# A change to a kernel

A Trainium2 kernel in raw Bass. Each change is traced through the code before it is run; then its result is given, and at the end why.

## The inputs

From the reference program:

~~~python
D_MODEL = 1024
BATCH = 1
SEQ = 256
DEPTH = 1
CHUNK = 64
RET_HEADS = 4
RET_DK = 128
RET_DV = 256
RET_QK_WIDTH = RET_HEADS * RET_DK
RET_V_WIDTH = RET_HEADS * RET_DV
LRU_WIDTH = 1024
LRU_BLOCKS = 4
LRU_BLOCK = LRU_WIDTH // LRU_BLOCKS
LRU_CONV = 4
LRU_C = 8.0
LRU_MIN_RAD = 0.9
LRU_MAX_RAD = 0.999
D_FF = 3 * D_MODEL
FFN_CONV = 3
ROPE_BASE = 10000.0
RMS_EPS = 1e-6
GN_EPS = 1e-6
IN_SIZES = (RET_QK_WIDTH, RET_QK_WIDTH, RET_V_WIDTH, RET_V_WIDTH,
            LRU_WIDTH, LRU_WIDTH, D_MODEL, D_MODEL)
D_IN = sum(IN_SIZES)
SPLIT_POINTS = tuple(sum(IN_SIZES[:i + 1]) for i in range(len(IN_SIZES) - 1))
DEPTH_2 = 2
D_MIX = D_MODEL
GLA_HEADS = 4
GLA_DV = 64
GLA_DK = GLA_DV // 2
GLA_GATE_RANK = 16
GLA_TAU = 16.0
GLA_CHUNK = 64
CONV_CH = D_MIX // 4
CONV_WIDTH = 31
SWA_Q_HEADS = 8
SWA_KV_HEADS = 2
SWA_HEAD_DIM = 64
SWA_WINDOW = 128
SWA_BLOCK = 128
D_FF_2 = 2816
LN_EPS = 1e-5
_drawn_inputs = setup_inputs
def setup_inputs(seed=0):
    out = dict(first_inputs(seed))
    for name, value in second_inputs(seed + 1).items():
        if name != "x":
            out[name + "_2"] = value
    return out
def setup_inputs(seed=0):
    import zlib
    import numpy as np
    out = dict(_drawn_inputs(seed))
    spreads = {}
    factors = {'merge_gate_b': 8.0,
     'ret_gn_w': 4.042,
     'lru_b_r': 52.164,
     'lru_b_i': 29.375,
     'ffn_conv_b': 2.881,
     'conv_ln_b_2': 3.617,
     'lru_conv_b': 3.187,
     'norm2_w': 2.786}
    for name, (base, spread) in spreads.items():
        noise = np.random.default_rng([zlib.crc32(name.encode()), seed]).standard_normal(out[name].shape)
        drawn = base * np.exp(spread * noise) if base else spread * noise
        out[name] = __import__('jax').numpy.asarray(drawn.astype(out[name].dtype))
    for name, factor in factors.items():
        out[name] = (out[name] * factor).astype(out[name].dtype)
    return out
~~~

## The kernel

This version passes the check below. Parts that the changes do not touch are left out, as marked.

~~~python
from contextlib import ExitStack
import numpy as np
import concourse.bass as bass
from concourse import mybir
F32 = mybir.dt.float32
F32R = mybir.dt.float32r
I32 = mybir.dt.int32
U8 = mybir.dt.uint8
ACT = mybir.ActivationFunctionType
ALU = mybir.AluOpType
AX = mybir.AxisListType.X
P = 128
T = 256
TT = T // P
D = 1024
KT = D // P
UC = 256
FT = UC // P
NS = 3
# ... lines 20 to 22 left out
LAYERS = 2
# ... lines 24 to 27 left out
LEV = 8
# ... lines 29 to 42 left out
UL_MIX = NF2 + 12
UL_WOUT = UL_MIX + 9
UL_UP_B = UL_WOUT + 4
UL = UL_UP_B + NF2 + 12
TOTAL_UNITS = U1_END + LAYERS * UL
QUERY_UNITS = [U1_END + UL * l + UL_MIX + 6 + n for l in range(LAYERS) for n in range(2)]
# ... lines 49 to 76 left out
    both, last = units[:-HELD], units[-HELD:]
    return [(c, t) for c in both for t in range(TT)] + [(c, t) for t in range(TT) for c in last]
def head_passes(units):
    first, both = units[:HELD], units[HELD:]
# ... lines 81 to 90 left out
        c += UL_UP_B
        order += head_passes(range(c, c + NF2)) + tail_passes(range(c + NF2, c + NF2 + 12))
    done = {key: n + 1 for n, key in enumerate(order)}
    return done, {c: max(done.get((c, t), 0) for t in range(TT)) for c in range(TOTAL_UNITS)}
DONE, USED = pass_counts()
(N_LRU, N_IN, N_UP1, N_F, N_L) = (-2, -1, 0, 1, 2)
# ... lines 97 to 102 stand in the diff
        return 2 + t
    return 4 + 4 * (i - 1) + t + 2 * (not post)
VCOL = 128
V1 = {"norm1": 0, "gate_b": 8, "gn": 24, "lconv_w": 32, "lconv_b": 64, "b_r": 72, "b_i": 80, "lam": 88,
      "norm2": 96, "norm_f": 104}
V1B = {"fconv_w": 0, "fconv_b": 72}
VL = {"norm": 0, "conv_w": 48, "conv_b": 110, "ln_g": 112, "ln_b": 114, "gla_g": 116}
def tables():
    t = {}
    a = np.arange(P)
    t["ident"] = np.eye(P)
# ... lines 114 to 119 left out
    half = (a[:, None] // 64 * 64 + np.arange(64)[None, :])
# ... lines 121 to 123 left out
        after = (a[:, None] > mid[None, :]) & (a[:, None] <= a[None, :])
        before = (a[:, None] > a[None, :]) & (a[:, None] <= mid[None, :])
# ... lines 126 to 139 left out
    names, at, parts = {}, 0, []
# ... lines 141 to 146 left out
COLS, TABLE, MASKS = tables()
NKEEP = COLS["alibi"][1]
NFIRST = COLS["lev"][0]
def after(eng, s, n, e=0):
# ... lines 151 to 154 left out
def build(nc, io, out):
    with ExitStack() as ctx:
        def sb(name, shape, dt=F32, scope=ctx):
            return scope.enter_context(nc.sbuf_tensor(name, shape, dt))
        def sem(name):
            return ctx.enter_context(nc.semaphore(name))
        x_t = sb("x_t", [P, TT, D])
        hn = sb("hn", [P, KT, T])
        sq = sb("sq", [P, KT, T])
        a_pair = sb("a_pair", [P, 2 * KT * T + 128], F32R)
        bs = ExitStack()
        b_pair = sb("b_pair", [P, 2 * KT * T + 128], F32R, scope=bs)
        bs.close()
        diag = sb("diag", [P, 32, P])
        b_rest = sb("b_rest", [P, 128])
        def operand_pair(space, at):
            both = space[:, at:at + 2 * KT * T].rearrange("p (s k n) -> p s k n", s=2, k=KT)
            return both[:, 0], both[:, 1]
        def a_tiles(stage):
            return operand_pair(a_pair, A_AT[stage])
# ... lines 175 to 180 stand in the diff
        keep = sb("keep", [P, NKEEP])
        def const(name):
            return keep[:, COLS[name][0]:COLS[name][1]]
        ident, means, headsel = const("ident"), const("means"), const("headsel")
        masks = sb("masks", [P, LEV - 1, 64], U8)
        vecs = sb("vecs", [P, 4, VCOL])
        var2, rstd2 = sb("var2", [P, 2]), sb("rstd2", [P, 2])
# ... lines 188 to 191 left out
        rb = sb("rb", [P, T])
# ... lines 193 to 196 left out
        sink_row = sb("sink_row", [1, LAYERS * 16])
        sinks = sb("sinks", [P, LAYERS, 16])
        glr_t = sb("glr_t", [32, T])
        w2aug = sb("w2aug", [17, LAYERS, P])
# ... lines 201 to 203 left out
        cos2, sin2 = sb("cos2", [P, T], scope=m1), sb("sin2", [P, T], scope=m1)
# ... lines 205 to 212 left out
        qk_raw, qk_sw, qk_rot = e_xl[:, :, 0:T], e2, e3
# ... lines 214 to 219 left out
        masks_f32 = e7[:, 0:2, :].rearrange("p k n -> p (k n)")[:, 0:(LEV - 1) * 64]
        pos_i, ang_t, ang = e4[:, 0, :].bitcast(I32), e5, e6
# ... lines 222 to 246 left out
        qe = sq[:, :, :].rearrange("p (t a) (b i) -> p t (a b) i", t=TT, b=2)
# ... lines 248 to 251 left out
        stream = [ctx.enter_context(nc.psum_tensor(f"stream{n}", [P, 512], F32)) for n in range(3)]
        psm = ctx.enter_context(nc.psum_tensor("psm", [P, 4, 512], F32))
        ps7 = ctx.enter_context(nc.psum_tensor("ps7", [P, 512], F32))
        raw_loaded = [sem(f"raw_loaded{s}") for s in range(NS)]
        w_hi_ready, w_split, w_half_split, unit_used = (sem(n) for n in (
            "w_hi_ready", "w_split", "w_half_split", "unit_used"))
# ... lines 258 to 268 stand in the diff
            "gain_loaded", "x_added", "y_squared", "x_squared", "xt_full", "pair_gated", "ht_full"))
        var8_ready, rstd8_ready = sem("var8_ready"), sem("rstd8_ready")
        op_ready, op_hi_ready, op_split = sem("op_ready"), sem("op_hi_ready"), sem("op_split")
# ... lines 272 to 279 stand in the diff
            "ez_ready", "lev_ready", "e_ready", "qe_ready", "ke_ready", "zeroed", "gate_ready"))
        half_done, pv_full, pt_full, pt_free = (sem(n) for n in ("half_done", "pv_full", "pt_full", "pt_free"))
        conv_full, centred, centred_var, conv_rstd = (sem(n) for n in (
            "conv_full", "centred", "centred_var", "conv_rstd"))
        near_done, og_sq, yc_ready, yc_sq, silu_in, silu_th, glu_th, gr_th = (sem(n) for n in (
            "near_done", "og_sq", "yc_ready", "yc_sq", "silu_in", "silu_th", "glu_th", "gr_th"))
        up_ready, diag_loaded, dve_tap, tap_product, pool_tap, pe_taps, gla_full, gla_free, ss_ready, ss_exp, p_ready = (sem(n) for n in (
            "up_ready", "diag_loaded", "dve_tap", "tap_product", "pool_tap", "pe_taps", "gla_full", "gla_free", "ss_ready", "ss_exp", "p_ready"))
        N_SMALL, N_LATE = 3, 3
# ... lines 289 to 304 left out
        def up_bank(g, t):
            return (stream[0], stream[1], stream[2], ps7)[2 * (g % 2) + t]
        def h_bank(g):
            return psm[:, 1 + 2 * (g % 2), :]
        def x_count(i, t, h):
            return 4 * i + 2 * t + h + 1
        def pair2(bank):
            return bank.rearrange("p (a b) -> p a b", a=2)
        block = ctx.enter_context(nc.Block())
        @block.sync
        def _(sp):
            def fill(c, halves):
                s = c % NS
                if c >= NS:
# ... lines 319 to 326 stand in the diff
                if i > N_F:
                    sp.wait_ge(x_ready, x_count(i - 1, 1, 1))
                sp.dma_start(gain[:, :], row.broadcast_to([P, D])).then_inc(gain_loaded, 16)
            def wide_up(first, second):
                return lambda r: [(wide(r)[:, :, 0:UC], first), (wide(r)[:, :, UC:2 * UC], second)]
            def wide_plain(src, n=4):
                return lambda r: [(wide(r)[:, 0:n // 2, :], src[:, 0:n // 2, :]), (wide(r)[:, n // 2:n, :], src[:, n // 2:n, :])]
            def plain(src, n=KT):
                return lambda r: [(r[:, 0:4, :], src[:, 0:4, :]), (r[:, 4:n, :], src[:, 4:n, :])]
            def pair(first, second):
                return lambda r: [(r[:, :, 0:P], first), (r[:, :, P:UC], second)]
# ... lines 338 to 347 stand in the diff
                if m == 0:
                    for n in range(2):
                        for k in range(0, KT, 4):
                            fill(c, wide_plain(w_in[:, k:k + 4, at + 512 * n:at + 512 * n + 512]))
                            c += 1
            for name in ("lru_w_r", "lru_w_i"):
                fill(c, plain(io[name][0].rearrange("b (k p) n -> p (b k) n", p=P)))
                c += 1
            for i in range(8):
                fill(c, plain(w_in[:, :, 5120 + UC * i:5120 + UC * i + UC]))
# ... lines 358 to 378 left out
            def ffn(c, l, f, i):
                g_rows, u_rows = rows(io["ffn_w_gate_2"][l, f]), rows(io["ffn_w_up_2"][l, f])
                for j in range(NF2):
# ... lines 382 to 385 left out
                    if f == 0 and j in (12, 14, 16, 18):
                        n = 4 * (j - 12)
                        sp.wait_ge(unit_used, USED[c - UL + UL_WOUT + 3 if l else U1_UP - 1])
                        sp.dma_start(diag[:, n:n + 8, :], io["conv_diag"][:, l, n:n + 8, :]).then_inc(diag_loaded, 16)
                down(c + NF2, io["ffn_w_down_2"][l, f], NF2)
            for l in range(LAYERS):
# ... lines 392 to 407 left out
                sp.wait_ge(psm_full, PSM_1 + PSM_L * l + PSM_CROSS + 1)
                load_gain(io["norm_g_2"][l, 3:4, :], N_L + 3 * l + 1)
                ffn(c0 + UL_UP_B, l, 1, N_L + 3 * l + 2)
            for t in range(TT):
                for h in range(2):
                    sp.wait_ge(x_ready, x_count(NORMS - 1, t, h))
                    sp.dma_start(out[0, t * P:t * P + P, 512 * h:512 * h + 512], halve(x_t, t, h)).then_inc(out_stored, 16)
            sp.wait_ge(out_stored, 4 * 16)
        @block.gpsimd
        def _(pool):
            done = {"root": 0, "head": 0}
            nc.gpsimd.memset(mhalf[:, :], -0.5).then_inc(pool_init, 1)
            nc.gpsimd.memset(one[:, :], 1.0).then_inc(pool_init, 1)
            nc.gpsimd.memset(ones_row[:, :], 1.0).then_inc(pool_init, 1)
            nc.gpsimd.memset(glr_t[:, :], 1.0).then_inc(pool_init, 1)
            pool.wait_ge(pool_init, 4)
            def inverse_root(to, of, n):
                done["root"] += 1
                pool.wait_ge(var_ready, done["root"])
# ... lines 427 to 433 stand in the diff
                for at in [0, 1] * post + [2, 3] * pre:
                    inverse_root(rs4[:, at:at + 1], var4[:, at:at + 1], 1)
                    if up is not None and at < 2:
                        half_lo(up + 1 + at)
            def power_heads(n):
                done["head"] += 1
                pool.wait_ge(var8_ready, done["head"])
                nc.gpsimd.tensor_tensor(rstd8[:, 0:n], var8[:, 0:n], mhalf[:, 0:1].broadcast_to([P, n]),
                                        ALU.pow).then_inc(rstd8_ready, 1)
            inverse_root(rstd2[:, :], var2[:, :], 2)
            pool.wait_ge(o_sq, 1)
            halves = sq[:, :, :].rearrange("p (h d) n -> p h d n", d=2)
# ... lines 446 to 449 left out
            for l in range(LAYERS):
                tile_roots(True, True)
                g_mix = G1_END + GL * l
                pool.wait_ge(group_evac, g_mix + 2)
                nc.gpsimd.memset(s_gla[:, :, :, 0:64], 0.0).then_inc(zeroed, 1)
                nc.gpsimd.memset(up[:, :, 0:TAPS - 1], 0.0).then_inc(zeroed, 1)
                for t in range(TT):
                    pool.wait_ge(group_evac, g_mix + 3)
# ... lines 458 to 479 left out
        def _(act):
            a_hi, _ = a_tiles(N_IN)
# ... lines 482 to 484 left out
                    act.wait_ge(y_squared, count["y"])
                if count["x"]:
                    act.wait_ge(x_squared, count["x"])
            def link(ins):
                count["chain"] += 1
# ... lines 490 to 496 stand in the diff
                s = c % NS
                act.wait_ge(raw_loaded[s], loads(c))
                if c >= NS:
                    act.wait_ge(unit_used, USED[c - NS])
                n = 16 if c in GATE_UNITS else UC
                nc.scalar.activation(w_hi[s][:, :, 0:n], raw[s][:, :, 0:n], ACT.Copy).then_inc(w_hi_ready, 1)
            def norm_hi():
                for k in range(KT):
                    count["normed"] += 1
                    act.wait_ge(normed, count["normed"])
                    nc.scalar.activation(a_hi[:, k, :], hn[:, k, :], ACT.Copy).then_inc(a_hi_ready, 1)
            def y_square(c, t, n, scale, ready=None):
# ... lines 509 to 525 left out
            def turned_hi(i, t, group, col):
                a_hi, _ = a_tiles(i)
                for q, (bank, ks) in enumerate(xt_parts(t)):
                    act.wait_ge(xt_full, xt_count(i, t, q))
                    for n, k in enumerate(ks):
                        ins = nc.scalar.activation(a_hi[:, k, t * P:t * P + P], bank[:, n * P:n * P + P], ACT.Identity,
                                                   scale=vecs[:, group, col + k:col + k + 1])
                    ins.then_inc(a_hi_ready, 1)
            def operand_hi(dst, src, ready, used=0):
                act.wait_ge(*ready)
                if used:
                    act.wait_ge(unit_used, USED[used - 1])
# ... lines 538 to 564 stand in the diff
            act.wait_ge(ang_ready, 1)
            nc.scalar.activation(sin2[:, :], ang[:, 0, :], ACT.Sin, scale=const("sgn")).then_inc(trig_ready, 1)
            act.wait_ge(ang_ready, 2)
            nc.scalar.activation(cos2[:, :], ang[:, 1, :], ACT.Sin).then_inc(trig_ready, 1)
            for u in range(4, 12):
                hi(u + 2)
                if u == 8:
                    act.wait_ge(lam_arg, 1)
                    nc.scalar.activation(sp_t[:, 1, :], sp_t[:, 0, :], ACT.Exp, scale=-1.0).then_inc(lam_exp, 1)
            act.wait_ge(group_evac, 12)
            act.wait_ge(rot_done, 1)
            for k in range(KT):
                nc.scalar.activation(xc[:, k, :], xl[:, k, 3:3 + T], ACT.Identity,
                                     bias=vecs[:, 0, V1["lconv_b"] + k:V1["lconv_b"] + k + 1],
                                     scale=vecs[:, 0, V1["lconv_w"] + 24 + k:V1["lconv_w"] + 25 + k]).then_inc(lru_conv0, 1)
# ... lines 580 to 583 left out
            nc.scalar.activation(sq[:, :, :], o_ret[:, :, :], ACT.Square).then_inc(o_sq, 1)
            for n in range(4):
# ... lines 586 to 588 left out
                nc.scalar.activation(g_ret[:, 2 * n:2 * n + 2, :], pair2(stream[u % 3][:, :]), ACT.Tanh,
                                     scale=0.5).then_inc(act_gate, 1)
            act.wait_ge(group_evac, 16)
            nc.scalar.activation(gel[:, :, :], y_lru[:, :, :], ACT.Square).then_inc(ge_sq, 1)
            for n in range(8):
# ... lines 594 to 601 left out
                for f in range(2):
                    k = 2 * (n % 4) + f
                    col = 8 * (n // 4) + k
                    nc.scalar.activation(dst[:, k, :], stream[g % 3][:, f * T:f * T + T], ACT.Tanh,
                                         bias=half_b[:, col:col + 1], scale=0.5).then_inc(act_gate, 1)
            act.wait_ge(group_evac, G1_RG + 4)
            nc.scalar.activation(a_lru[:, :, :], la, ACT.Exp).then_inc(lru_act, 1)
            nc.scalar.activation(la, la, ACT.Tanh).then_inc(lru_act, 1)
            for n in range(8):
# ... lines 611 to 616 left out
                for f in range(2):
                    k = 2 * (n % 4) + f
                    col = 16 + 8 * (n // 4) + k
                    nc.scalar.activation(dst[:, k, :], stream[g % 3][:, f * T:f * T + T], ACT.Tanh,
                                         bias=half_b[:, col:col + 1], scale=0.5).then_inc(act_gate, 1)
                if n == 0:
                    act.wait_ge(ge_cube, 1)
                    nc.scalar.activation(gel[:, :, :], gel[:, :, :], ACT.Tanh, scale=SQ2PI * GELU_C).then_inc(ge_th, 1)
                    operand_hi(b_tiles(B_RETO)[0], o_ret[:, :, :], op(2), U1_GATES)
                    act.wait_ge(lru_act, 1)
                    nc.scalar.activation(a_sq[:, :, :], a_lru[:, :, :], ACT.Square).then_inc(lru_act, 1)
# ... lines 628 to 648 left out
            def hidden_hi(j):
                act.wait_ge(group_evac, G1_UP + j + 1)
                nc.scalar.activation(h_hi[:, j, :], hb[:, j % 3, :], ACT.Copy).then_inc(h_hi_ready, 1)
            def gelu_tanh(j):
                act.wait_ge(cube_ready, j + 1)
                nc.scalar.activation(th[:, j % 3, :], cub[:, j % 3, :], ACT.Tanh, scale=SQ2PI * GELU_C).then_inc(th_ready, 1)
            for j in range(NF1):
                act.wait_ge(unit_used, USED[U1_UP + j])
                nc.scalar.activation(cg[:, j % 3, :], stream[(G1_UP + j) % 3][:, 0:T], ACT.Identity,
                                     bias=vecs[:, 1, V1B["fconv_b"] + j:V1B["fconv_b"] + j + 1],
                                     scale=vecs[:, 1, V1B["fconv_w"] + 2 * NF1 + j:V1B["fconv_w"] + 2 * NF1 + j + 1]
# ... lines 660 to 684 left out
            def ffn(c0, f):
# ... lines 686 to 688 left out
                for j in range(NF2):
                    g = j // 2
                    if j % 2:
                        for t in range(TT):
                            act.wait_ge(unit_used, DONE[c0 + j, t])
                            act.wait_ge(rstd_ready, root_count(norm_of(f), False, t))
                            nc.scalar.activation(th_t[:, 2 * (g % 2) + t, :], up_bank(g, t)[:, 0:UC], ACT.Tanh,
                                                 scale=rs4[:, 2 + t:3 + t]).then_inc(th_ready, 1)
# ... lines 697 to 730 left out
            for l in range(LAYERS):
# ... lines 732 to 750 left out
                def tap_products(first, to):
                    act.wait_ge(up_ready, l + 1)
                    for n in range(first, to):
# ... lines 754 to 757 left out
                        nc.scalar.activation(tap_ring[:, SUM_AT[n] % RING_N, :] if tap else tap_sum[f], up[:, f, tap:tap + T],
                                             ACT.Copy, scale=vecs[:, 2 + l, at:at + 1]).then_inc(tap_product, 1)
                act.wait_ge(unit_used, USED[cm])
                act.wait_ge(rstd_ready, root_count(N_L + 3 * l, False, 1))
                for t in range(TT):
                    ins = nc.scalar.activation(vg[:, t, :], stream[gm % 3][:, t * T:t * T + T], ACT.Identity,
                                               scale=rs4[:, 2 + t:3 + t])
                ins.then_inc(group_evac, 1)
# ... lines 766 to 779 left out
                act.wait_ge(group_evac, gm + 5)
                nc.scalar.activation(th2[:, :, :], th2[:, :, :], ACT.Tanh, scale=0.5).then_inc(glu_th, 1)
# ... lines 782 to 786 left out
                nc.scalar.activation(vs[:, :, :], ps7[:, 0:T].rearrange("p (t n) -> p t n", t=TT), ACT.Copy).then_inc(ps7_free, 1)
                act.wait_ge(psm_full, psm0 + PSM_CROSS + 1)
                nc.scalar.activation(s_cross[:, :, :], psm[:, :, 0:P], ACT.Copy).then_inc(psm_free, 1)
# ... lines 790 to 796 left out
                nc.scalar.activation(sq2[:, :, :], pair2(psm[:, 3, :]), ACT.Square).then_inc(og_sq, 1)
                nc.scalar.activation(og[:, :, :], pair2(psm[:, 3, :]), ACT.Copy).then_inc(gla_free, 1)
                turned_probabilities(0, [psm[:, m, :] for m in range(3)])
                act.wait_ge(group_evac, gm + 9)
                nc.scalar.activation(th2[:, :, :], gr[:, :, :], ACT.Tanh, scale=0.5).then_inc(gr_th, 1)
# ... lines 802 to 831 left out
        def _(dve):
            V = nc.vector
            chain = {"n": 0, "e": 0}
            count = {"a_lo": 0, "op_lo": 0}
            def mark(ins):
                chain["n"] += 1
                ins.then_inc(dve_chain, 1)
                return chain["n"]
            def link(ins):
                after(dve, dve_chain, mark(ins), chain["e"])
            def lo(c):
# ... lines 843 to 849 stand in the diff
                                ALU.subtract).then_inc(w_split, 1)
            def operand_lo(dst, src, hi_part):
                count["op_lo"] += 1
                dve.wait_ge(op_hi_ready, count["op_lo"])
                V.tensor_tensor(dst, src, hi_part.bitcast(F32), ALU.subtract).then_inc(op_split, 1)
            def inv_rms(p7):
                dve.wait_ge(ps7_full, p7 + 1)
                V.tensor_copy(rb[:, :], ps7[:, T:2 * T]).then_inc(ps7_free, 1)
                dve.wait_ge(ps7_free, p7 + 1)
            def normalise(group, col):
                def lo_tile(k):
                    dve.wait_ge(a_hi_ready, k + 1)
                    V.tensor_tensor(a_lo[:, k, :], hn[:, k, :], a_hi[:, k, :].bitcast(F32),
                                    ALU.subtract).then_inc(a_split, 1)
                for k in range(KT):
                    V.scalar_tensor_tensor(out=hn[:, k, :], in0=psm[:, k // 2, k % 2 * T:k % 2 * T + T],
                                           scalar=vecs[:, group, col + k:col + k + 1],
                                           in1=rb[:, :], op0=ALU.mult, op1=ALU.mult).then_inc(normed, 1)
# ... lines 868 to 871 left out
            def turned_lo(i, t, group, col):
                a_hi, a_lo = a_tiles(i)
                for q, (bank, ks) in enumerate(xt_parts(t)):
                    dve.wait_ge(a_hi_ready, KT + xt_count(i, t, q))
                    for n, k in enumerate(ks):
                        tok = slice(t * P, t * P + P)
                        V.scalar_tensor_tensor(out=a_lo[:, k, tok], in0=bank[:, n * P:n * P + P],
                                               scalar=vecs[:, group, col + k:col + k + 1],
                                               in1=a_hi[:, k, tok].bitcast(F32), op0=ALU.mult,
                                               op1=ALU.subtract).then_inc(a_split, 1)
# ... lines 882 to 888 left out
            def add_half(c, t, n):
                dve.wait_ge(unit_used, DONE[c, t])
                V.tensor_tensor(halve(x_t, t, n), halve(x_t, t, n), y_bank(t, n), ALU.add).then_inc(x_added, 1)
# ... lines 892 to 894 left out
            def residual(i, t, gained_at):
                dve.wait_ge(rstd_ready, root_count(i, True, t))
                for h in range(2):
                    dve.wait_ge(dve_chain, gained_at[h])
                    V.scalar_tensor_tensor(out=halve(x_t, t, h), in0=halve(y_gain, t, h), scalar=rs4[:, t:t + 1],
                                           in1=halve(x_t, t, h), op0=ALU.mult, op1=ALU.add).then_inc(x_ready, 1)
# ... lines 901 to 909 left out
            def angles(n):
                two_pi = 2 * np.pi
                c1 = 6.28125
                c2 = round((two_pi - c1) * 2 ** 20) / 2 ** 20
                c3 = two_pi - c1 - c2
                shift, offset = ((0.0, 0.0), (0.25, np.pi / 2))[n]
                if n == 0:
                    link(V.tensor_copy(ang_t[:, 0, :], pos_i))
                    link(V.tensor_scalar(ang_t[:, 1, :], ang_t[:, 0, :], const("invf"), None, ALU.mult))
                r = ang[:, n, :]
                link(V.tensor_scalar(ang_t[:, 2, :], ang_t[:, 1, :], 1 / two_pi, shift, ALU.mult, ALU.add))
                link(V.tensor_scalar(ang_t[:, 2, :], ang_t[:, 2, :], MAGIC, -MAGIC, ALU.add, ALU.add))
                link(V.scalar_tensor_tensor(out=r, in0=ang_t[:, 2, :], scalar=-c1, in1=ang_t[:, 1, :],
                                            op0=ALU.mult, op1=ALU.add))
                for cn in (c2, c3):
# ... lines 925 to 949 stand in the diff
            for n in range(4):
                u = 4 + n
                if n == 0:
                    mark(V.tensor_tensor(qk_raw, qk_raw, over_tiles(cos2[:, :]), ALU.mult))
                elif n == 1:
                    rot1 = mark(V.tensor_tensor(qk_sw[:, :, :], qk_sw[:, :, :], over_tiles(sin2[:, :]), ALU.mult))
# ... lines 956 to 961 stand in the diff
                    m = slice(n - 1, n + 1)
                    for t in range(TT):
                        ins = V.tensor_reduce(v_sum[:, t, m], pair2(y_bank(t, n // 2)), AX, ALU.add)
                    link(ins)
                    for t in range(TT):
                        total = v_sum[:, t, m].rearrange("p (h o) -> p h o", o=1).broadcast_to([P, 2, DV])
                        ins = V.scalar_tensor_tensor(out=pair2(v_ret[:, t, 512 * (n // 2):512 * (n // 2) + 512]), in0=total,
                                                     scalar=-1.0 / DV, in1=pair2(y_bank(t, n // 2)),
                                                     op0=ALU.mult, op1=ALU.add)
                    ins.then_inc(group_evac, 2)
                if n == 3:
                    dve.wait_ge(late_loaded, 16 * N_LATE)
                    V.tensor_copy(masks[:, :, :].rearrange("p n i -> p (n i)"), masks_f32)
# ... lines 975 to 980 left out
                    V.tensor_tensor(sp_t[:, 0, :], lam, sp_t[:, 3, :], ALU.max).then_inc(lam_arg, 1)
                    V.tensor_scalar(sp_t[:, 2, :], lam, 0.0, 4.0, ALU.min, ALU.mult)
            dve.wait_ge(rot_done, 1)
            link(V.memset(xl[:, :, 0:3], 0.0))
            for n in range(4):
# ... lines 986 to 988 left out
                V.tensor_copy(xl[:, 2 * n:2 * n + 2, 3:3 + T], pair2(stream[u % 3][:, :])).then_inc(group_evac, 1)
                if n == 0:
                    dve.wait_ge(lam_exp, 1)
# ... lines 992 to 1000 left out
            for n in range(4):
# ... lines 1002 to 1004 left out
                V.tensor_copy(y_lru[:, 2 * n:2 * n + 2, :], pair2(stream[u % 3][:, :])).then_inc(group_evac, 1)
# ... lines 1006 to 1010 left out
                if n < 3:
                    tap = 2 - n
                    for k in range(KT):
                        if n == 0:
                            dve.wait_ge(lru_conv0, k + 1)
                        else:
                            dve.wait_ge(dve_chain, at[k])
# ... lines 1018 to 1030 left out
            for n in range(4):
                u = 16 + n
                lo(u + 2)
                dve.wait_ge(act_gate, n + 1)
                V.scalar_tensor_tensor(out=g_ret[:, 2 * n:2 * n + 2, :], in0=g_ret[:, 2 * n:2 * n + 2, :], scalar=1.0,
                                       in1=pair2(stream[u % 3][:, :]), op0=ALU.add, op1=ALU.mult).then_inc(group_evac, 1)
# ... lines 1037 to 1044 left out
            for n in range(8):
                if n % 4 == 3:
                    lo(U1_RG + n // 4 + 2)
                dve.wait_ge(act_gate, 4 + 2 * n + 2)
# ... lines 1049 to 1055 left out
                ins.then_inc(group_evac, 1)
# ... lines 1057 to 1059 left out
            dve.wait_ge(group_evac, 20)
# ... lines 1061 to 1065 left out
            for n in range(8):
                lo(U1_GATES + n + 2)
                dve.wait_ge(act_gate, 20 + 2 * n + 2)
                dst = (ga if n < 4 else gb)[:, 2 * (n % 4):2 * (n % 4) + 2, :]
                V.tensor_scalar(dst, dst, 0.5, 0.5, ALU.mult, ALU.add).then_inc(group_evac, 1)
                if n == 1:
                    operand_lo(b_tiles(B_RETO)[1], o_ret[:, :, :], b_tiles(B_RETO)[0])
                if n == 2:
                    dve.wait_ge(lru_act, 3)
# ... lines 1075 to 1440 left out
        def _(pe):
            passed = {"n": 0}
            a_hi, a_lo = a_tiles(N_IN)
            def mm(dst, lhs, rhs, start, stop):
                return nc.tensor.matmul(dst, lhs, rhs, start=start, stop=stop, skip_group_check=True)
            def split_unit(c):
                pe.wait_ge(w_split, c + 1)
            def end_pass(ins, c, t=0):
                passed["n"] += 1
                assert DONE[c, t] == passed["n"], (c, t)
                ins.then_inc(unit_used, 1)
            def feature_major(s, dst, tiles, hi_t, lo_t, first, last, kts=range(KT), ready=None):
                for n, (lhs, at) in enumerate(tiles):
                    for k in kts:
                        if ready and n == 0:
                            ready(k)
                        to = dst[:, at:at + T]
# ... lines 1458 to 1465 left out
            def token_major(s, dst, col, width, at, begin, a_hi, a_lo, tiles=range(TT), ready=None):
                for t in tiles:
                    to = dst[:, at + t * width:at + t * width + width]
# ... lines 1469 to 1509 left out
            def spin(bank, n):
                for _ in range(n):
                    mm(bank[:, 0:P], ident, ident, True, True)
            def turn(i, t, src):
                for bank, ks in xt_parts(t):
                    pe.wait_ge(x_ready, x_count(i, t, ks[0] // 4))
                    for n, k in enumerate(ks):
                        ins = nc.tensor.transpose(bank[:, n * P:n * P + P], src[:, t, k * P:k * P + P], ident)
                    ins.then_inc(xt_full, 1)
            def bank_free(g):
                if g > 2:
                    pe.wait_ge(group_evac, g - 2)
            def a_ready(i, t):
                return lambda k: pe.wait_ge(a_split, KT + 2 * KT * i + KT * t + k + 1)
            def inverse_rms(rstd):
# ... lines 1525 to 1546 stand in the diff
                feature_major(c % NS, bank, BOTH[0:1], hi_t, lo_t, True, False, ready=ready)
                if between:
# ... lines 1549 to 1557 stand in the diff
                if u == 4:
                    pe.wait_ge(ps7_free, PS7_SINK)
# ... lines 1560 to 1565 stand in the diff
                    ins = mm(ps7[:, 4 * t + h:4 * t + h + 1], sq[:, 2 * h, t * P:t * P + P], means[:, 1:2],
                             t + h == 0, t == 1 and h == 3)
                return ins
            for u in range(8, 20):
                if u == 17:
                    pe.wait_ge(ps7_free, PS7_1)
                    project(u, u, stream[u % 3], a_hi, a_lo, between=lambda: head_variance(0))
                    head_variance(1).then_inc(stat_full, 1)
                else:
                    project(u, u, stream[u % 3], a_hi, a_lo)
                if u == 9:
                    pe.wait_ge(rot_done, 1)
# ... lines 1578 to 1655 left out
            def ffn(c0, f, i, next_turn):
                a_hi, a_lo = a_tiles(i - 1)
# ... lines 1658 to 1674 left out
            for l in range(LAYERS):
# ... lines 1676 to 1680 left out
                a_hi, a_lo = a_tiles(i)
# ... lines 1682 to 1706 left out
                def window_scores(b):
# ... lines 1708 to 1710 left out
                    for n in range(4):
                        half, j = n % 2, 2 * b + n // 2
# ... lines 1713 to 1832 left out
                def window_out():
                    for h in range(SWH):
                        f, part = h // 2, slice(SWD * (h % 2), SWD * (h % 2) + SWD)
                        half, j = h // 4, h % 4
# ... lines 1837 to 1839 left out
                        to = stream[f // 2]
# ... lines 1841 to 1887 left out
def kernel(**inputs):
# ... lines 1889 to 1892 left out
    vec_rows = np.zeros((P, 4, VCOL), np.float32)
# ... lines 1894 to 1906 left out
    gate2 = np.concatenate([np.asarray(inputs["gla_w_gate2_2"]), np.asarray(inputs["gla_b_gate_2"])[:, None]], axis=1)
# ... lines 1908 to 1921 left out
    io = {name: nc.dram_tensor(f"in_{name}", a.shape, mybir.dt.from_np(a.dtype), kind="ExternalInput").ap()
# ... lines 1923 to 1927 left out
~~~

## The check

Each version is built for the chip and then run in the instruction-level simulator with its race detector on. The run must end, and the outputs must be finite and agree with the reference within bounds. A version can fail by a data race, a semaphore race, a deadlock, NaN or inf, wrong values, a read of memory that it has not written, or a refusal by the build. The simulator fills memory that was never written with NaN and refuses most reads of bytes that still belong to an earlier tile.

## Change 1, to the kernel above

~~~diff
--- before.py
+++ after.py
@@ -97,6 +97,8 @@
 NORMS = N_L + 3 * LAYERS
 B_RG, B_RETO, B_OUT, B_MIX = range(4)
 A_AT = {N_IN: 4, N_LRU: 16, N_UP1: 16, N_F: 0, N_L: 16, N_L + 1: 0, N_L + 2: 0, N_L + 3: 16, N_L + 4: 0}
+E_AT = 48
+EARLY = 2
 B_AT = {B_RG: 16, B_RETO: 16, B_OUT: 0, B_MIX: 0}
 def root_count(i, post, t):
     if i == N_UP1:
@@ -175,6 +177,7 @@
         def b_tiles(stage):
             return operand_pair(b_pair, B_AT[stage])
         a_hi, a_lo = a_tiles(N_IN)
+        e_hi, e_lo = operand_pair(b_pair, E_AT)
         raw = [sb(f"raw{s}", [P, KT, UC]) for s in range(NS)]
         w_hi = [sb(f"w_hi{s}", [P, KT, UC], F32R) for s in range(NS)]
         w_lo = [sb(f"w_lo{s}", [P, KT, UC], F32R) for s in range(NS)]
@@ -258,11 +261,14 @@
         rg_done, group_evac = sem("rg_done"), sem("group_evac")
         psm_full, psm_free, ps7_full, ps7_free, stat_full = (sem(n) for n in (
             "psm_full", "psm_free", "ps7_full", "ps7_free", "stat_full"))
-        x_loaded, ident_loaded, vecs_loaded, small_loaded, late_loaded = (sem(n) for n in (
-            "x_loaded", "ident_loaded", "vecs_loaded", "small_loaded", "late_loaded"))
-        x_turned, x_stat, vecs_turned, out_stored = (sem(n) for n in (
-            "x_turned", "x_stat", "vecs_turned", "out_stored"))
-        pool_init, dve_chain, act_chain = sem("pool_init"), sem("dve_chain"), sem("act_chain")
+        x_loaded, early_loaded = [sem(f"x_loaded{h}") for h in range(2)], [sem(f"early_loaded{n}") for n in range(2 * EARLY)]
+        early_w_hi, early_w_split, early_hi_ready, early_split = (sem(n) for n in (
+            "early_w_hi", "early_w_split", "early_hi_ready", "early_split"))
+        ident_loaded, first_loaded, vecs_loaded, small_loaded, late_loaded = (sem(n) for n in (
+            "ident_loaded", "first_loaded", "vecs_loaded", "small_loaded", "late_loaded"))
+        x_turned, x_stat, vecs_turned, vecs_ready, out_stored = (sem(n) for n in (
+            "x_turned", "x_stat", "vecs_turned", "vecs_ready", "out_stored"))
+        pool_init, dve_chain, act_chain, pool_chain = (sem(n) for n in ("pool_init", "dve_chain", "act_chain", "pool_chain"))
         x_ready, var_ready, rstd_ready, normed, a_hi_ready, a_split = (sem(n) for n in (
             "x_ready", "var_ready", "rstd_ready", "normed", "a_hi_ready", "a_split"))
         gain_loaded, x_added, y_squared, x_squared, xt_full, pair_gated, ht_full = (sem(n) for n in (
@@ -272,8 +278,8 @@
         hb_ready = sem("hb_ready")
         th_ready, h_hi_ready, h_split, tap_ready, conv_done, csq_ready, cube_ready = (sem(n) for n in (
             "th_ready", "h_hi_ready", "h_split", "tap_ready", "conv_done", "csq_ready", "cube_ready"))
-        ang_ready, trig_ready, swapped, rot_done, act_gate, lam_arg, lam_exp, lru_conv0, lru_act = (sem(n) for n in (
-            "ang_ready", "trig_ready", "swapped", "rot_done", "act_gate", "lam_arg", "lam_exp", "lru_conv0", "lru_act"))
+        ang_ready, trig_ready, rot_done, act_gate, lam_arg, lam_exp, lru_conv0, lru_act = (sem(n) for n in (
+            "ang_ready", "trig_ready", "rot_done", "act_gate", "lam_arg", "lam_exp", "lru_conv0", "lru_act"))
         o_pair, o_sq, ge_sq, ge_cube, ge_th, ge_done, v_ready, sqrt_done = (sem(n) for n in (
             "o_pair", "o_sq", "ge_sq", "ge_cube", "ge_th", "ge_done", "v_ready", "sqrt_done"))
         ez_ready, lev_ready, e_ready, qe_ready, ke_ready, zeroed, gate_ready = (sem(n) for n in (
@@ -319,8 +325,8 @@
                     sp.wait_ge(w_split, c - NS + 1)
                     if c - NS in POOL_UNITS:
                         sp.wait_ge(w_half_split, POOL_UNITS.index(c - NS) + 1)
-                elif c:
-                    sp.wait_ge(raw_loaded[c - 1], 32)
+                elif c == EARLY:
+                    sp.wait_ge(early_loaded[1], 16)
                 for dst, src in halves(raw[s]):
                     sp.dma_start(dst, src).then_inc(raw_loaded[s], 16)
             def load_gain(row, i):
@@ -338,10 +344,18 @@
             def interleaved(first, second):
                 return lambda r: [(r[:, :, SWD * (2 * j + g):SWD * (2 * j + g) + SWD], src[:, :, SWD * j:SWD * j + SWD])
                                   for j in range(2) for g, src in enumerate((first, second))]
-            sp.dma_start(x_t[:, :, :], io["x"][0].rearrange("(t p) d -> p t d", p=P)).then_inc(x_loaded, 16)
             w_in = rows(io["w_in"][0])
-            c = 0
-            for at, m in ((0, 2), (512, 2), (1024, 0), (3072, 4), (4096, 4), (2048, 4)):
+            x_rows = io["x"][0].rearrange("(t p) d -> p t d", p=P)
+            def early(c, h):
+                sp.dma_start(raw[c][:, 4 * h:4 * h + 4, :],
+                             w_in[:, 4 * h:4 * h + 4, UC * c:UC * c + UC]).then_inc(early_loaded[2 * c + h], 16)
+            for h in range(2):
+                sp.dma_start(x_t[:, :, 512 * h:512 * h + 512], x_rows[:, :, 512 * h:512 * h + 512]).then_inc(x_loaded[h], 16)
+                early(0, h)
+            early(1, 0)
+            early(1, 1)
+            c = EARLY
+            for at, m in ((512, 2), (1024, 0), (3072, 4), (4096, 4), (2048, 4)):
                 for i in range(m):
                     fill(c, plain(w_in[:, :, at + UC * i:at + UC * i + UC]))
                     c += 1
@@ -427,7 +441,7 @@
                 nc.gpsimd.tensor_tensor(to, of, mhalf[:, 0:1].broadcast_to([P, n]), ALU.pow).then_inc(rstd_ready, 1)
             def half_lo(c):
                 s = c % NS
-                pool.wait_ge(w_hi_ready, c + 1)
+                pool.wait_ge(w_hi_ready, c + 1 - EARLY)
                 nc.gpsimd.tensor_tensor(w_lo[s][:, 4:KT, :], raw[s][:, 4:KT, :], w_hi[s][:, 4:KT, :].bitcast(F32),
                                         ALU.subtract).then_inc(w_half_split, 1)
             def tile_roots(post, pre, up=None):
@@ -490,7 +504,7 @@
                 ins.then_inc(act_chain, 1)
                 act.wait_ge(act_chain, count["chain"])
             def loads(c):
-                return 32 * (c // NS + 1 + sum(q <= c and q % NS == c % NS for q in QUERY_UNITS))
+                return 32 * (c // NS + (c % NS >= EARLY) + sum(q <= c and q % NS == c % NS for q in QUERY_UNITS))
             def hi(c):
                 if c >= TOTAL_UNITS:
                     return
@@ -538,27 +552,49 @@
                 nc.scalar.activation(dst, src, ACT.Copy).then_inc(op_hi_ready, 1)
             def op(n):
                 return op_ready, n
+            def early_hi(k):
+                act.wait_ge(vecs_ready, 1)
+                act.wait_ge(x_turned, k // 2 + 1)
+                nc.scalar.activation(e_hi[:, k, :], psm[:, k // 2, k % 2 * T:k % 2 * T + T], ACT.Identity,
+                                     scale=vecs[:, 0, V1["norm1"] + k:V1["norm1"] + k + 1]).then_inc(early_hi_ready, 1)
+            def early_w(c, h):
+                act.wait_ge(early_loaded[2 * c + h], 16)
+                nc.scalar.activation(w_hi[c][:, 4 * h:4 * h + 4, :], raw[c][:, 4 * h:4 * h + 4, :], ACT.Copy).then_inc(early_w_hi, 1)
+            staged = sq[:, 0:2, :].rearrange("p a b -> p (a b)")
             act.dma_start(keep[:, 0:NFIRST], io["table"][:, 0:NFIRST]).then_inc(ident_loaded, 16)
-            act.dma_start(sq[:, 0:2, :].rearrange("p a b -> p (a b)"), io["vec_rows"]).then_inc(vecs_loaded, 16)
-            act.wait_ge(x_loaded, 16)
+            act.dma_start(staged[:, 0:VCOL], io["vec_rows"][:, 0:VCOL]).then_inc(first_loaded, 16)
+            for k in range(2):
+                early_hi(k)
+            early_w(0, 0)
+            for k in range(2, 6):
+                early_hi(k)
+            early_w(0, 1)
+            for k in range(6, KT):
+                early_hi(k)
+            act.dma_start(pos_i, io["positions"].broadcast_to([P, T])).then_inc(small_loaded, 16)
+            act.dma_start(sink_row[:, :], io["sink_row"]).then_inc(small_loaded, 16)
+            act.dma_start(w2aug[:, :, :].rearrange("p l n -> p (l n)"), io["gate2"]).then_inc(small_loaded, 16)
+            act.dma_start(staged[:, VCOL:4 * VCOL], io["vec_rows"][:, VCOL:4 * VCOL]).then_inc(vecs_loaded, 16)
+            early_w(1, 0)
+            early_w(1, 1)
+            for h in range(2):
+                act.wait_ge(x_loaded[h], 16)
             for t in range(TT):
                 nc.scalar.activation(x_scrap[:, t, :], x_t[:, t, :], ACT.Square,
                                      accum_out=ms2[:, t:t + 1]).then_inc(x_stat, 1)
-            hi(0)
-            act.dma_start(pos_i, io["positions"].broadcast_to([P, T])).then_inc(small_loaded, 16)
-            act.dma_start(sink_row[:, :], io["sink_row"]).then_inc(small_loaded, 16)
-            act.dma_start(w2aug[:, :, :].rearrange("p l n -> p (l n)"), io["gate2"]).then_inc(small_loaded, 16)
-            act.dma_start(masks_f32, io["masks"]).then_inc(late_loaded, 16)
-            act.dma_start(keep[:, NFIRST:NKEEP], io["table"][:, NFIRST:NKEEP]).then_inc(late_loaded, 16)
-            norm_hi()
-            hi(1)
             for u in range(4):
-                hi(u + 2)
+                if u != 1:
+                    hi(u + 2)
                 act.wait_ge(unit_used, USED[u])
                 for half in range(2):
                     to, of = 64 * half, 64 * (1 - half)
-                    nc.scalar.activation(qk_sw[to:to + 64, 2 * u:2 * u + 2, :], pair2(stream[u % 3][of:of + 64, :]),
-                                         ACT.Copy).then_inc(swapped, 1)
+                    nc.scalar.activation(qk_sw[to:to + 64, 2 * u:2 * u + 2, :], pair2(stream[u % 3][of:of + 64, :]), ACT.Copy)
+                nc.scalar.activation(qk_raw[:, 2 * u:2 * u + 2, :], pair2(stream[u % 3][:, :]), ACT.Copy).then_inc(group_evac, 1)
+                if u == 0:
+                    hi(3)
+                    norm_hi()
+            act.dma_start(masks_f32, io["masks"]).then_inc(late_loaded, 16)
+            act.dma_start(keep[:, NFIRST:NKEEP], io["table"][:, NFIRST:NKEEP]).then_inc(late_loaded, 16)
             act.wait_ge(a_split, KT)
             act.dma_start(hn[:, 0:6, :].rearrange("p k n -> p (k n)"),
                           io["table"][:, COLS["ret"][0]:COLS["ret"][1]]).then_inc(late_loaded, 16)
@@ -843,7 +879,7 @@
                 if c >= TOTAL_UNITS:
                     return
                 s = c % NS
-                dve.wait_ge(w_hi_ready, c + 1)
+                dve.wait_ge(w_hi_ready, c + 1 - EARLY)
                 n = 16 if c in GATE_UNITS else UC
                 ks = slice(0, 4 if c in POOL_UNITS else KT)
                 V.tensor_tensor(w_lo[s][:, ks, 0:n], raw[s][:, ks, 0:n], w_hi[s][:, ks, 0:n].bitcast(F32),
@@ -925,25 +961,43 @@
                     link(V.scalar_tensor_tensor(out=r, in0=ang_t[:, 2, :], scalar=-cn, in1=r, op0=ALU.mult, op1=ALU.add))
                 link(V.tensor_scalar(r, r, offset, 3.1415925, ALU.add, ALU.min))
                 V.tensor_scalar(r, r, -3.1415925, None, ALU.max).then_inc(ang_ready, 1)
+            def early_lo(k):
+                dve.wait_ge(early_hi_ready, k // 2 * 2 + 2)
+                V.scalar_tensor_tensor(out=e_lo[:, k, :], in0=psm[:, k // 2, k % 2 * T:k % 2 * T + T],
+                                       scalar=vecs[:, 0, V1["norm1"] + k:V1["norm1"] + k + 1],
+                                       in1=e_hi[:, k, :].bitcast(F32), op0=ALU.mult, op1=ALU.subtract).then_inc(early_split, 1)
+            def early_w(c, h):
+                dve.wait_ge(early_w_hi, 2 * c + h + 1)
+                half = slice(4 * h, 4 * h + 4)
+                V.tensor_tensor(w_lo[c][:, half, :], raw[c][:, half, :], w_hi[c][:, half, :].bitcast(F32),
+                                ALU.subtract).then_inc(w_split if h else early_w_split, 1)
+            dve.wait_ge(vecs_turned, 1)
+            V.tensor_copy(vecs[:, 0, :], stream[2][:, 0:VCOL]).then_inc(vecs_ready, 1)
+            dve.wait_ge(vecs_ready, 1)
+            for k in range(2):
+                early_lo(k)
+            early_w(0, 0)
+            for k in range(2, 6):
+                early_lo(k)
+            early_w(0, 1)
+            for k in range(6, KT):
+                early_lo(k)
+            early_w(1, 0)
+            early_w(1, 1)
             dve.wait_ge(x_stat, TT)
             V.tensor_scalar(var2[:, :], ms2[:, :], 1 / D, RMS_EPS, ALU.mult, ALU.add).then_inc(var_ready, 1)
-            dve.wait_ge(x_turned, 4)
+            lo(2)
+            lo(3)
             inv_rms(PS7_N0)
-            dve.wait_ge(vecs_turned, 1)
-            ins = V.tensor_copy(vecs[:, :, :], stream[2][:, :].rearrange("p (g c) -> p g c", g=4))
-            lo(0)
-            link(ins)
             normalise(0, V1["norm1"])
-            lo(1)
-            for u in range(4):
-                lo(u + 2)
-                dve.wait_ge(swapped, 2 * u + 2)
-                V.tensor_copy(qk_raw[:, 2 * u:2 * u + 2, :], pair2(stream[u % 3][:, :])).then_inc(group_evac, 1)
-                if u == 0:
-                    dve.wait_ge(small_loaded, 16 * N_SMALL)
-                if u < 2:
-                    angles(u)
+            lo(4)
+            lo(5)
+            dve.wait_ge(small_loaded, 16 * N_SMALL)
+            angles(0)
+            angles(1)
             dve.wait_ge(trig_ready, 2)
+            V.tensor_tensor(cos2[:, :], cos2[:, :], rb[:, :], ALU.mult)
+            link(V.tensor_tensor(sin2[:, :], sin2[:, :], rb[:, :], ALU.mult))
             dve.wait_ge(group_evac, 4)
             def over_tiles(ap):
                 return ap.rearrange("p (o n) -> p o n", o=1).broadcast_to([P, KT, T])
@@ -956,6 +1010,9 @@
                 elif n == 2:
                     dve.wait_ge(dve_chain, rot1)
                     V.tensor_tensor(qk_rot[:, :, :], qk_raw, qk_sw[:, :, :], ALU.add).then_inc(rot_done, 1)
+                if n == 0:
+                    dve.wait_ge(vecs_turned, 2)
+                    V.tensor_copy(vecs[:, 1:4, :], psm[:, 1, 0:3 * VCOL].rearrange("p (g c) -> p g c", g=3)).then_inc(vecs_ready, 1)
                 lo(u + 2)
                 if n % 2:
                     dve.wait_ge(unit_used, USED[u])
@@ -1525,22 +1582,38 @@
                 for t in range(TT):
                     ins = mm(ps7[:, T + t * P:T + t * P + P], rstd[:, t:t + 1].broadcast_to([P, P]), ident, t == 0, t == 1)
                 ins.then_inc(ps7_full, 1)
+            staged = sq[:, 0:2, :].rearrange("p a (b c) -> p (a b) c", b=2)
             pe.wait_ge(ident_loaded, 16)
-            pe.wait_ge(x_loaded, 16)
-            for k in range(KT):
-                for t in range(TT):
-                    at = (k % 2) * T + t * P
-                    ins = nc.tensor.transpose(psm[:, k // 2, at:at + P], x_t[:, t, k * P:k * P + P], ident)
-                if k % 2:
-                    ins.then_inc(x_turned, 1)
-            pe.wait_ge(rstd_ready, 1)
-            inverse_rms(rstd2)
-            pe.wait_ge(vecs_loaded, 16)
-            staged = sq[:, 0:2, :].rearrange("p a (b c) -> p (a b) c", b=2)
-            for n in range(4):
-                ins = nc.tensor.transpose(stream[2][:, n * P:n * P + P], staged[:, n, :], ident)
-            ins.then_inc(vecs_turned, 1)
-            spin(stream[1], 14)
+            pe.wait_ge(first_loaded, 16)
+            nc.tensor.transpose(stream[2][:, 0:P], staged[:, 0, :], ident).then_inc(vecs_turned, 1)
+            for h in range(2):
+                pe.wait_ge(x_loaded[h], 16)
+                for k in range(4 * h, 4 * h + 4):
+                    for t in range(TT):
+                        at = (k % 2) * T + t * P
+                        ins = nc.tensor.transpose(psm[:, k // 2, at:at + P], x_t[:, t, k * P:k * P + P], ident)
+                    if k % 2:
+                        ins.then_inc(x_turned, 1)
+                spin(stream[1], 4)
+            def early_unit(c, middle=None):
+                to, h, l = stream[c], w_hi[c], w_lo[c]
+                for k in range(KT):
+                    if k == 0:
+                        pe.wait_ge(early_w_split, c + 1)
+                    if k == KT // 2:
+                        if middle:
+                            middle()
+                        split_unit(c)
+                    pe.wait_ge(early_split, k + 1)
+                    for f in range(2):
+                        at, n = slice(f * T, f * T + T), slice(f * P, f * P + P)
+                        mm(to[:, at], h[:, k, n], e_hi[:, k, :], k + f == 0, False)
+                        mm(to[:, at], h[:, k, n], e_lo[:, k, :], False, False)
+                        ins = mm(to[:, at], l[:, k, n], e_hi[:, k, :], False, k == KT - 1 and f == 1)
+                end_pass(ins, c)
+            def norm_roots():
+                pe.wait_ge(rstd_ready, 1)
+                inverse_rms(rstd2)
             def project(c, g, bank, hi_t, lo_t, ready=None, between=None):
                 split_unit(c)
                 bank_free(g)
@@ -1549,9 +1622,15 @@
                     between()
                 end_pass(feature_major(c % NS, bank, BOTH[1:2], hi_t, lo_t, False, True), c)
             for u in range(8):
-                if u < 4:
-                    project(u, u, stream[u % 3], a_hi, a_lo, (lambda k: pe.wait_ge(a_split, k + 1)) if u == 0 else None)
+                if u < EARLY:
+                    early_unit(u, norm_roots if u else None)
+                elif u < 4:
+                    project(u, u, stream[u % 3], e_hi, e_lo)
                 else:
+                    if u == 4:
+                        pe.wait_ge(a_split, KT)
+                    if u == 6:
+                        pe.wait_ge(vecs_ready, 2)
                     n, m = divmod(u - 4, 2)
                     for t in range(TT):
                         wide_pass(u, t, y_bank(t, n), a_hi, a_lo, range(4 * m, 4 * m + 4), m == 0, m == 1)
@@ -1560,6 +1639,10 @@
                     pe.wait_ge(pool_init, 2)
                     pe.wait_ge(small_loaded, 16 * N_SMALL)
                     mm(ps7[:, 0:LAYERS * 16], ones_row[:, :], sink_row[:, :], True, True).then_inc(ps7_full, 1)
+                    pe.wait_ge(vecs_loaded, 16)
+                    for n in range(3):
+                        ins = nc.tensor.transpose(psm[:, 1, n * P:n * P + P], staged[:, n + 1, :], ident)
+                    ins.then_inc(vecs_turned, 1)
             def head_variance(t):
                 pe.wait_ge(o_pair, 1)
                 for h in range(HEADS):
~~~

### Trace

1. The diff, in order.
 - `E_AT = 48`, `EARLY = 2`; `e_hi, e_lo` are views of `b_pair`.
 - Semaphores: `x_loaded` becomes two, `early_loaded` is four; `early_w_hi`, `early_w_split`, `early_hi_ready`, `early_split`, `first_loaded`, `vecs_ready`, `pool_chain` are added; `swapped` goes.
 - SP: `fill` waits at c == 2; x and units 0, 1 come in halves.
 - Pool and DVE: `w_hi_ready` thresholds drop by 2; on ACT `loads(c)` changes.
 - ACT: `early_hi`, `early_w`, DMAs moved, `qk_raw` evacuated here.
 - DVE: `early_lo`, `early_w`, `rb` folded into `cos2`/`sin2`, vecs copied in two parts.
 - PE: transposes by halves, `early_unit`, `norm_roots`, late vec transposes into `psm[:, 1]`.

2. Extent of `e_hi`/`e_lo`. `b_pair` holds 2*8*256+128 = 4224 columns; 48+4096 = 4144 fits. Could a later b operand overwrite e too soon? PE reads e in units 0..3. ACT waits `USED[3]` before evacuating unit 3, and the first visible b operand, `operand_hi(b_tiles(B_RETO)[0], ...)`, is issued after that. DVE's low parts wait on `op_hi_ready`. The `diag` loads, which share these bytes, come in the feed-forward. Closed.

3. Load counts. `loads(2)` = 32*(0+1) = 32; `loads(3)` = 32*1, since unit 0 no longer uses `raw_loaded[0]`; `loads(4)` = 32; `loads(5)` = 64. `fill(3)` waits `w_split` >= 1, incremented by DVE `early_w(0,1)`, after both DVE halves and the ACT reads behind them. `fill(5)` waits `w_split` 3. Each early half has its own semaphore, and shared ones are waited on at their full total (48 for small and late). This respects the Trainium skill's DMA page, by which only a full count shows that the data has landed.

4. Weight counts. `w_hi_ready`: `hi(2)` makes 1, `hi(3)` 2, `hi(4)` 3, `hi(5)` 4, then `hi(6)` 5; `lo(c)` waits c-1, which matches. `w_split`: units 0 and 1 give 1 and 2, `lo(2)` 3, `lo(3)` 4. `early_w_split` gets one per unit, and PE waits c+1. `hi(3)` overwrites `w_hi[0]` only after `USED[0]`, and `lo(3)` follows it. The skipped call at u == 1 is the `hi(3)` made at u == 0, so no unit is lost or doubled.

5. First vecs. PE waits `ident_loaded` and `first_loaded`, transposes group 0 into `stream[2][:, 0:128]` and increments `vecs_turned`. DVE copies and increments `vecs_ready`; ACT and DVE both wait on 1. Does unit 2 overwrite `stream[2]` early? `split_unit(2)` needs `w_split` 3, later on DVE than the waited copy. Closed.

6. PSUM collision in the early split. Bank k//2 is finished at `x_turned` k//2+1. ACT reads it for k = 0, 1; DVE waits `early_hi_ready` 2, so both ACT reads have ended. At k = 7 DVE waits 8. ACT meanwhile works in a later bank, PE in another. `spin(stream[1], 4)` touches no psm bank. Closed.

7. `early_unit` flags. The first matmul (k = 0, f = 0) has start true and clears the bank's bits; the f = 1 columns start with clear bits and overwrite. That is one of the two idioms the Trainium skill's PSUM page lists, and the spin residue in `stream[1]` goes the same way. Three products per k and f are w_hi*e_hi, w_hi*e_lo, w_lo*e_hi. `end_pass` runs once per unit, as `project` did.

8. Deadlock? Unit 1's middle waits `rstd_ready` 1: pool needs `var_ready`, DVE needs `x_stat` 2, ACT gets there after `early_w(1,1)`, with no PE dependency except `x_turned`. DVE then runs `lo(2)` and `lo(3)`; `hi(3)` needs unit 0 only. `inv_rms` gets `ps7_full` from the middle of unit 1. ACT's `norm_hi` waits on `normed`, after that. `lo(4)` needs ACT past u = 1, `lo(5)` needs unit 2, whose weights are split already. Unit 3 needs `group_evac` 1 from ACT. No cycle.

9. Evacuation. The swapped copies carry no increment, yet precede the `qk_raw` copy on ACT, whose queue is strict FIFO; its increment covers all three. DVE waits `group_evac` 4 before reading. Values 1..4 come from ACT alone, and DVE's next increments come after that wait, so counts do not mix.

10. Normalisation. Units 0..3 now use x times `norm1` without the root. Multiplying `cos2` and `sin2` by `rb`, which holds one value per token, scales both rotary terms. `trig_ready` 2 precedes this, and the `link` on the `sin2` product comes after the `cos2` product on the same queue. v still uses the normalised `a_hi`, `a_lo` after `a_split` 8.

11. Late vecs. PE at u == 4 waits `vecs_loaded` and transposes groups 1..3 into `psm[:, 1, 0:384]`. `a_split` 8 means DVE's normalise has finished all psm reads. DVE waits `vecs_turned` 2, copies, makes `vecs_ready` 2; PE waits for it at u == 6, when `y_bank(t, 1)` begins. `y_bank` is in left-out lines; the wait fits bank 1 belonging to n = 1. Cycle? DVE's copy needs `lo(5)`, trig and `group_evac` 4, none needing unit 6; `lo(6)` comes after it. The staged rows in `sq` live until DVE writes `st_ret`, later.

12. Moved DMAs. `pos_i` now lands while ACT squares into `x_scrap`, whose placement is in left-out lines; the printed lines show no overlap. Masks and the table tail move later, still counted by `late_loaded` 48. The `hn` DMA still waits `a_split` 8, after both readers of `hn`.

13. Weighing: no printed line fails. The riskiest new access is the borrowed bank `psm[:, 1]`, closed by `pe.wait_ge(vecs_ready, 2)` at u == 6 and by `a_split` 8 before it. What remains open is only the unseen placement of `x_scrap` and `y_bank`. The forecast is that the version passes.

Verdict before the run: it passes the check (chance of passing: 75 in 100).

### Result

The version passed the check.

## Why change 1 passed

A near version failed with a data race:

~~~text
PsumBankConflict: PSUM bank conflict (core 0): DVE READ(psm) and the earlier Activation READ(psm) both use PSUM bank 3, partitions 0-31, and nothing orders them: the earlier instruction is Activation instruction #4 and engine DVE is only synchronized with Activation instructions through #3.
Prior Instruction I-1116 : ACT Activation wait:S[x_turned]>=1 out=[dt.float32r@b_pair_set+304:[[4224, 128], [1, 256]]] in=[dt.float32@psm_set+256:[[2048, 128], [1, 256]], 0, dt.float32@vecs_set+1:[[512, 128], [1, 1]], 0] func=ActivationFunctionType.Identity  update:S[early_hi_ready]++1
[cut]
~~~

From that version to this one:

~~~diff
--- before.py
+++ after.py
@@ -963,5 +963,5 @@
                 V.tensor_scalar(r, r, -3.1415925, None, ALU.max).then_inc(ang_ready, 1)
             def early_lo(k):
-                dve.wait_ge(early_hi_ready, k + 1)
+                dve.wait_ge(early_hi_ready, k // 2 * 2 + 2)
                 V.scalar_tensor_tensor(out=e_lo[:, k, :], in0=psm[:, k // 2, k % 2 * T:k % 2 * T + T],
                                        scalar=vecs[:, 0, V1["norm1"] + k:V1["norm1"] + k + 1],
~~~

The easiest place to break is the split of the early operand. ACT's `early_hi(k)` and DVE's `early_lo(k)` both read `psm[:, k // 2, ...]`, two k values to a bank. Different columns do not help. The Trainium skill's PSUM page states that two engines on one bank and quadrant at once collide, ScalarE read against VectorE read included, and the message applies that rule.

The near version had `dve.wait_ge(early_hi_ready, k + 1)`. For k = 0 it waits for 1, so DVE may read columns 0 to 255 of bank 0 of `psm` while ACT's k = 1 instruction reads columns 256 to 511. The message names that ACT side: `psm_set+256`, output at `b_pair_set+304` (48 + 256), wait `x_turned` >= 1, which is `k // 2 + 1` for k = 1. It reports DVE ordered only through instruction #3 while ACT's read is #4. Its bank 3 is likely the first of `psm`, after the three `stream` tensors. The DVE instruction is cut off; k = 0 is likely.

The passing line `k // 2 * 2 + 2` gives 2, 2, 4, 4, 6, 6, 8, 8. Both ACT reads of a bank therefore end before DVE enters it, while PE writes each pair before `x_turned` lets ACT in. The passing run shows no conflict in the simulator; a chip run is not run.

The trace in hindsight. The forecast was right. Step 6 decided it: it asked whether ACT and DVE meet in one bank and closed that with the pair wait, 2 for k = 0 and 8 for k = 7, which is the line the near version lacks.

Step 8 is false in "with no PE dependency except `x_turned`": `early_hi` also does `act.wait_ge(vecs_ready, 1)`, which DVE raises only after PE's first `vecs_turned`. No cycle follows, since PE makes that transpose before the x transposes.

Steps 11 and 12 rested on the left-out `y_bank` and `x_scrap`. The pass settles both doubts for the simulator.

To carry over. When two engines are set to read one PSUM tensor piece by piece, count how many pieces share a bank, and check that the second engine's wait covers the first engine's last read in that bank, not merely the piece it needs.
